# Rework of the GpSimd split and pooling arithmetic, of the reciprocal waits, and of the VectorE order in the attention score loop

A Trainium2 kernel in raw Bass, reviewed for correctness before it was run.

## The reference

~~~python
import jax, jax.numpy as jnp
from jax import lax
import numpy as np
D_MODEL = 1024
BATCH = 1
SEQ = 1024
DEPTH = 2
HEAD_DIM = 64
POOL_WIDTH = D_MODEL // 4
POOL_WINDOWS = (2, 4, 8, 16)
N_POOL_GROUPS = len(POOL_WINDOWS)
POOL_GC = POOL_WIDTH // N_POOL_GROUPS
ATTN_WIDTH = D_MODEL - POOL_WIDTH
N_ATTN_HEADS = ATTN_WIDTH // HEAD_DIM
DIL_PATTERNS = ((128, 1), (512, 4), (2048, 16))
HEADS_PER_PATTERN = N_ATTN_HEADS // len(DIL_PATTERNS)
ROT_DIM = HEAD_DIM // 4
ROPE_THETA = 500000.0
BLK = 128
D_FF = 4 * D_MODEL
PLE_DIM = 256
EPS = 1e-6
def rmsnorm(x, g):
    xf = x.astype(jnp.float32)
    y = xf * lax.rsqrt(jnp.mean(xf * xf, axis=-1, keepdims=True) + EPS)
    return (y * g.astype(jnp.float32)).astype(x.dtype)
def rotary_tables(positions, dtype):
    inv_freq = ROPE_THETA ** (-jnp.arange(0, ROT_DIM, 2, dtype=jnp.float32) / ROT_DIM)
    ang = positions.astype(jnp.float32)[..., None] * inv_freq
    return jnp.cos(ang)[:, :, None, :].astype(dtype), jnp.sin(ang)[:, :, None, :].astype(dtype)
def apply_partial_rotary(x, cos, sin):
    half = ROT_DIM // 2
    x1 = x[..., :half]
    x2 = x[..., half:ROT_DIM]
    rot = jnp.concatenate([x1 * cos - x2 * sin, x2 * cos + x1 * sin], axis=-1)
    return jnp.concatenate([rot, x[..., ROT_DIM:]], axis=-1)
def pool_mixer(u, w, scale):
    B, S, _ = u.shape
    ug = u.reshape(B, S, N_POOL_GROUPS, POOL_GC).astype(jnp.float32)
    c = lax.cumsum(ug, axis=1)
    c0 = jnp.pad(c, ((0, 0), (1, 0), (0, 0), (0, 0)))
    t = jnp.arange(S, dtype=jnp.int32)
    win = jnp.array(POOL_WINDOWS, dtype=jnp.int32)
    lo = jnp.maximum(t[:, None] + 1 - win[None, :], 0)
    c_lo = jnp.take_along_axis(c0, lo[None, :, :, None], axis=1)
    cnt = (t[:, None] + 1 - lo).astype(jnp.float32)
    y = ((c - c_lo) / cnt[None, :, :, None] - ug).astype(u.dtype)
    y = jnp.einsum('bsgc,gcd->bsgd', y, w).reshape(B, S, POOL_WIDTH)
    return y * scale
def dilated_window_attention(q, k, v, window, dil):
    B, S, H, Dh = q.shape
    steps = window // dil
    L = -(-S // (dil * BLK)) * BLK
    pad = L * dil - S
    nb = L // BLK
    def to_strided(a):
        a = jnp.pad(a, ((0, 0), (0, pad), (0, 0), (0, 0)))
        a = a.reshape(B, L, dil, H, Dh).transpose(0, 2, 1, 3, 4)
        return a.reshape(B, dil, nb, BLK, H, Dh)
    def with_prev(a):
        prev = jnp.pad(a[:, :, :-1], ((0, 0), (0, 0), (1, 0), (0, 0), (0, 0), (0, 0)))
        return jnp.concatenate([prev, a], axis=3)
    qs = to_strided(q)
    kb = with_prev(to_strided(k))
    vb = with_prev(to_strided(v))
    s = jnp.einsum('brnqhd,brnkhd->brnhqk', qs, kb,
                   preferred_element_type=jnp.float32) * (HEAD_DIM ** -0.5)
    qi = jnp.arange(nb)[:, None] * BLK + jnp.arange(BLK)[None, :]
    ki = jnp.arange(nb)[:, None] * BLK - BLK + jnp.arange(2 * BLK)[None, :]
    dist = qi[:, :, None] - ki[:, None, :]
    valid = (dist >= 0) & (dist <= steps) & (ki[:, None, :] >= 0)
    s = jnp.where(valid[None, None, :, None], s, -jnp.inf)
    m = jnp.max(s, axis=-1, keepdims=True)
    e = jnp.exp(s - m)
    l = jnp.sum(e, axis=-1, keepdims=True)
    o = jnp.einsum('brnhqk,brnkhd->brnqhd', e / l, vb.astype(jnp.float32))
    lse = (m + jnp.log(l))[..., 0]
    o = o.reshape(B, dil, L, H, Dh).transpose(0, 2, 1, 3, 4).reshape(B, L * dil, H, Dh)[:, :S]
    lse = lse.transpose(0, 1, 2, 4, 3).reshape(B, dil, L, H).transpose(0, 2, 1, 3)
    lse = lse.reshape(B, L * dil, H)[:, :S]
    return o, lse
def dilated_mixer(q, k, v):
    outs, lses = [], []
    for g, (window, dil) in enumerate(DIL_PATTERNS):
        sl = slice(g * HEADS_PER_PATTERN, (g + 1) * HEADS_PER_PATTERN)
        o, lse = dilated_window_attention(q[:, :, sl], k[:, :, sl], v[:, :, sl], window, dil)
        outs.append(o)
        lses.append(lse)
    wts = jax.nn.softmax(jnp.stack(lses, axis=0), axis=0)
    o = jnp.concatenate([outs[g] * wts[g][..., None] for g in range(len(DIL_PATTERNS))], axis=2)
    B, S = q.shape[0], q.shape[1]
    return o.reshape(B, S, ATTN_WIDTH).astype(q.dtype)
def first_inputs(seed: int = 0) -> dict:
    key = jax.random.key(seed)
    ks = jax.random.split(key, 16)
    f32 = jnp.float32
    n_in = POOL_WIDTH + 3 * ATTN_WIDTH
    return {
        "x": jax.random.normal(ks[0], (BATCH, SEQ, D_MODEL), f32),
        "p": jax.random.normal(ks[1], (DEPTH, BATCH, SEQ, PLE_DIM), f32),
        "positions": jnp.broadcast_to(jnp.arange(SEQ, dtype=jnp.int32), (BATCH, SEQ)),
        "norm1": 1.0 + 0.02 * jax.random.normal(ks[2], (DEPTH, D_MODEL), f32),
        "w_in": jax.random.normal(ks[3], (DEPTH, D_MODEL, n_in), f32) * D_MODEL ** -0.5,
        "pool_w": jax.random.normal(ks[4], (DEPTH, N_POOL_GROUPS, POOL_GC, POOL_GC), f32) * POOL_GC ** -0.5,
        "pool_scale": 1.0 + 0.02 * jax.random.normal(ks[5], (DEPTH, POOL_WIDTH), f32),
        "w_out": jax.random.normal(ks[6], (DEPTH, POOL_WIDTH + ATTN_WIDTH, D_MODEL), f32) * (POOL_WIDTH + ATTN_WIDTH) ** -0.5,
        "norm2": 1.0 + 0.02 * jax.random.normal(ks[7], (DEPTH, D_MODEL), f32),
        "w_up": jax.random.normal(ks[8], (DEPTH, D_MODEL, D_FF), f32) * D_MODEL ** -0.5,
        "w_down": jax.random.normal(ks[9], (DEPTH, D_FF, D_MODEL), f32) * D_FF ** -0.5,
        "norm3": 1.0 + 0.02 * jax.random.normal(ks[10], (DEPTH, D_MODEL), f32),
        "w_gate": jax.random.normal(ks[11], (DEPTH, D_MODEL, D_MODEL), f32) * D_MODEL ** -0.5,
        "w_ple": jax.random.normal(ks[12], (DEPTH, PLE_DIM, D_MODEL), f32) * PLE_DIM ** -0.5,
        "final_norm": 1.0 + 0.02 * jax.random.normal(ks[13], (D_MODEL,), f32),
    }
def first_block(x, p, positions, norm1, w_in, pool_w, pool_scale, w_out, norm2, w_up, w_down,
              norm3, w_gate, w_ple, final_norm):
    B, S, _ = x.shape
    cos, sin = rotary_tables(positions, x.dtype)
    h = x
    for i in range(DEPTH):
        hn = rmsnorm(h, norm1[i])
        z = hn @ w_in[i]
        u = z[..., :POOL_WIDTH]
        q, k, v = jnp.split(z[..., POOL_WIDTH:], 3, axis=-1)
        q = apply_partial_rotary(q.reshape(B, S, N_ATTN_HEADS, HEAD_DIM), cos, sin)
        k = apply_partial_rotary(k.reshape(B, S, N_ATTN_HEADS, HEAD_DIM), cos, sin)
        v = v.reshape(B, S, N_ATTN_HEADS, HEAD_DIM)
        pool_out = pool_mixer(u, pool_w[i], pool_scale[i])
        attn_out = dilated_mixer(q, k, v)
        h = h + jnp.concatenate([pool_out, attn_out], axis=-1) @ w_out[i]
        hn = rmsnorm(h, norm2[i])
        h = h + jnp.square(jax.nn.relu(hn @ w_up[i])) @ w_down[i]
        gate = jax.nn.sigmoid(rmsnorm(h, norm3[i]) @ w_gate[i])
        h = h + gate * (p[i] @ w_ple[i])
    return rmsnorm(h, final_norm)
DEPTH_2 = 1
ATT_HEAD_DIM = 64
D_ATT = D_MODEL // 2
N_ATT_HEADS = D_ATT // ATT_HEAD_DIM
D_CONV = D_MODEL // 2
N_CONV_GROUPS = 8
CONV_WIDTH = 31
Q_BLOCK = 128
LN_EPS = 1e-5
GATE_INIT_STD = 0.02
DEEPNORM_ALPHA = (2 * DEPTH_2) ** 0.25
DEEPNORM_BETA = (8 * DEPTH_2) ** -0.25
IN_WIDTHS = (D_ATT, D_ATT, D_ATT, D_ATT, D_CONV, D_CONV, D_CONV, D_MODEL, D_MODEL)
D_IN = sum(IN_WIDTHS)
def _split_points():
    pts, acc = [], 0
    for w in IN_WIDTHS[:-1]:
        acc += w
        pts.append(acc)
    return pts
def layer_norm(x, g, b):
    xf = x.astype(jnp.float32)
    mu = jnp.mean(xf, axis=-1, keepdims=True)
    var = jnp.mean(jnp.square(xf - mu), axis=-1, keepdims=True)
    return ((xf - mu) * lax.rsqrt(var + LN_EPS) * g + b).astype(x.dtype)
def stick_breaking_attention(q, k, v):
    S = q.shape[1]
    scale = ATT_HEAD_DIM ** -0.5
    outs = []
    for blk in range(S // Q_BLOCK):
        q0 = blk * Q_BLOCK
        q1 = q0 + Q_BLOCK
        qb = q[:, q0:q1]
        kb = k[:, :q1]
        vb = v[:, :q1]
        z = jnp.einsum('bthd,bshd->bhts', qb, kb).astype(jnp.float32) * scale
        t_pos = q0 + jnp.arange(Q_BLOCK)[:, None]
        s_pos = jnp.arange(q1)[None, :]
        causal = s_pos < t_pos
        log_fail = jnp.where(causal, jax.nn.log_sigmoid(-z), 0.0)
        later = lax.cumsum(log_fail, axis=3, reverse=True) - log_fail
        w = jnp.where(causal, jnp.exp(jax.nn.log_sigmoid(z) + later), 0.0)
        outs.append(jnp.einsum('bhts,bshd->bthd', w.astype(vb.dtype), vb))
    return jnp.concatenate(outs, axis=1)
def causal_depthwise_conv(u, w, b):
    C = u.shape[-1]
    up = jnp.pad(u, ((0, 0), (CONV_WIDTH - 1, 0), (0, 0)))
    out = lax.conv_general_dilated(up, w[:, None, :].astype(u.dtype), window_strides=(1,), padding='VALID',
                                   dimension_numbers=('NWC', 'WIO', 'NWC'), feature_group_count=C)
    return out + b
def hybrid_layer(x, w_in, b_in, conv_w, conv_b, conv_ln_g, conv_ln_b,
                 w_att_proj, w_conv_proj, b_conv_proj, w_out, ln_g, ln_b):
    B, S, _ = x.shape
    u = jnp.einsum('bsd,de->bse', x, w_in) + b_in
    q, k, v, z_att, glu_a, glu_b, z_conv, g_att, g_conv = jnp.split(u, _split_points(), axis=-1)
    heads = lambda t: t.reshape(B, S, N_ATT_HEADS, ATT_HEAD_DIM)
    att = stick_breaking_attention(heads(q), heads(k), heads(v)).reshape(B, S, D_ATT)
    att_branch = jnp.einsum('bsc,cd->bsd', att * jax.nn.silu(z_att), w_att_proj)
    c = glu_a * jax.nn.sigmoid(glu_b)
    c = causal_depthwise_conv(c, conv_w, conv_b)
    c = jax.nn.silu(layer_norm(c, conv_ln_g, conv_ln_b))
    conv_branch = jnp.einsum('bsc,cd->bsd', c * jax.nn.silu(z_conv), w_conv_proj) + b_conv_proj
    merged = jax.nn.sigmoid(g_att) * att_branch + jax.nn.sigmoid(g_conv) * conv_branch
    y = jnp.einsum('bsd,de->bse', merged, w_out)
    return layer_norm(DEEPNORM_ALPHA * x + y, ln_g, ln_b)
def second_inputs(seed: int = 0) -> dict:
    key = jax.random.key(seed)
    ks = jax.random.split(key, 13)
    L, D = DEPTH_2, D_MODEL
    nrm = lambda k, shape, s: jax.random.normal(k, shape, jnp.float32) * s
    x = nrm(ks[0], (BATCH, SEQ, D), 1.0)
    col_scale = jnp.ones((D_IN,), jnp.float32).at[2 * D_ATT:3 * D_ATT].set(DEEPNORM_BETA)
    w_in = nrm(ks[1], (L, D, D_IN), D ** -0.5) * col_scale
    b_in = nrm(ks[2], (L, D_IN), GATE_INIT_STD)
    conv_w = nrm(ks[3], (L, CONV_WIDTH, D_CONV), CONV_WIDTH ** -0.5)
    conv_b = nrm(ks[4], (L, D_CONV), GATE_INIT_STD)
    conv_ln_g = 1.0 + nrm(ks[5], (L, D_CONV), GATE_INIT_STD)
    conv_ln_b = nrm(ks[6], (L, D_CONV), GATE_INIT_STD)
    w_att_proj = nrm(ks[7], (L, D_ATT, D), D_ATT ** -0.5 * DEEPNORM_BETA)
    w_conv_proj = nrm(ks[8], (L, D_CONV, D), D_CONV ** -0.5 * DEEPNORM_BETA)
    b_conv_proj = nrm(ks[9], (L, D), GATE_INIT_STD)
    w_out = nrm(ks[10], (L, D, D), D ** -0.5 * DEEPNORM_BETA)
    ln_g = 1.0 + nrm(ks[11], (L, D), GATE_INIT_STD)
    ln_b = nrm(ks[12], (L, D), GATE_INIT_STD)
    return {'x': x, 'w_in': w_in, 'b_in': b_in, 'conv_w': conv_w, 'conv_b': conv_b,
            'conv_ln_g': conv_ln_g, 'conv_ln_b': conv_ln_b, 'w_att_proj': w_att_proj,
            'w_conv_proj': w_conv_proj, 'b_conv_proj': b_conv_proj, 'w_out': w_out,
            'ln_g': ln_g, 'ln_b': ln_b}
def second_block(x, w_in, b_in, conv_w, conv_b, conv_ln_g, conv_ln_b,
              w_att_proj, w_conv_proj, b_conv_proj, w_out, ln_g, ln_b):
    for l in range(DEPTH_2):
        x = hybrid_layer(x, w_in[l], b_in[l], conv_w[l], conv_b[l], conv_ln_g[l], conv_ln_b[l],
                         w_att_proj[l], w_conv_proj[l], b_conv_proj[l], w_out[l], ln_g[l], ln_b[l])
    return x
_first_inputs = second_inputs
def second_inputs(seed=0):
    import zlib
    import numpy as np
    out = dict(_first_inputs(seed))
    spreads = {}
    factors = {'b_in': 8.0,
     'conv_b': 8.0,
     'conv_ln_g': 8.0,
     'conv_ln_b': 8.0,
     'b_conv_proj': 8.0,
     'ln_g': 2.829,
     'ln_b': 2.887}
    for name, (base, spread) in spreads.items():
        noise = np.random.default_rng([zlib.crc32(name.encode()), seed]).standard_normal(out[name].shape)
        drawn = base * np.exp(spread * noise) if base else spread * noise
        out[name] = __import__('jax').numpy.asarray(drawn.astype(out[name].dtype))
    for name, factor in factors.items():
        out[name] = (out[name] * factor).astype(out[name].dtype)
    return out
_narrow_inputs = second_inputs
def second_inputs(seed=0):
    out = dict(_narrow_inputs(seed))
    wider = {'conv_ln_g': 6.31, 'conv_ln_b': 6.52, 'ln_g': 3.18, 'ln_b': 3.18}
    for name, times in wider.items():
        mean = out[name].mean()
        out[name] = (mean + times * (out[name] - mean)).astype(out[name].dtype)
    return out
def setup_inputs(seed=0):
    out = dict(first_inputs(seed))
    for name, value in second_inputs(seed + 1).items():
        if name != "x":
            out[name + "_2"] = value
    return out
def reference(
    x, p, positions, norm1, w_in, pool_w, pool_scale, w_out, norm2, w_up, w_down, norm3, w_gate,
    w_ple, final_norm, w_in_2, b_in_2, conv_w_2, conv_b_2, conv_ln_g_2, conv_ln_b_2,
    w_att_proj_2, w_conv_proj_2, b_conv_proj_2, w_out_2, ln_g_2, ln_b_2,
):
    x = first_block(
        x, p, positions, norm1, w_in, pool_w, pool_scale, w_out, norm2, w_up, w_down, norm3,
        w_gate, w_ple, final_norm,
    )
    return second_block(
        x, w_in_2, b_in_2, conv_w_2, conv_b_2, conv_ln_g_2, conv_ln_b_2, w_att_proj_2,
        w_conv_proj_2, b_conv_proj_2, w_out_2, ln_g_2, ln_b_2,
    )
_drawn_inputs = setup_inputs
def setup_inputs(seed=0):
    import zlib
    import numpy as np
    out = dict(_drawn_inputs(seed))
    spreads = {}
    factors = {'norm1': 4.762,
     'pool_scale': 5.034,
     'norm3': 200.0,
     'norm2': 8.0,
     'p': 4.289,
     'w_gate': 6.149,
     'w_ple': 4.282}
    for name, (base, spread) in spreads.items():
        noise = np.random.default_rng([zlib.crc32(name.encode()), seed]).standard_normal(out[name].shape)
        drawn = base * np.exp(spread * noise) if base else spread * noise
        out[name] = __import__('jax').numpy.asarray(drawn.astype(out[name].dtype))
    for name, factor in factors.items():
        out[name] = (out[name] * factor).astype(out[name].dtype)
    return out
~~~

## The kernel before

This version passed the check below.

Parts that the change does not touch are left out, as marked.

~~~python
import math
import numpy as np
import concourse.bass as bass
from concourse import mybir
F32 = mybir.dt.float32
F32R = mybir.dt.float32r
I32 = mybir.dt.int32
ALU = mybir.AluOpType
ACT = mybir.ActivationFunctionType
P = 128
KC = 8
S = 1024
HALF = 512
ROUND = 12582912.0
TWO_PI = 2.0 * math.pi
PI_A = 6.28125
PI_B = float(np.float32(np.round((TWO_PI - PI_A) * 2 ** 20) / 2 ** 20))
PI_C = float(np.float32(TWO_PI - PI_A - PI_B))
BIG = 1.0e30
W_IN, W_OUT, FFN, GATE = 0, 20, 28, 92
PANELS = 108
BLOCKS = 4
HN1, CAT, HN2, HID, PLE, HN3 = 0, 8, 16, 24, 56, 58
SOURCES = 66
COMBINE = 14
ROTARY_STEPS, FFN_STEPS = 24, 8
STEPS = ROTARY_STEPS + BLOCKS * FFN_STEPS
TABLE_SIN, TABLE_COS = 8, 10
UNITS = 32
GROUPS = 3
GLU, QKV, Z_ATT, G_ATT, Z_CONV, G_CONV, W_OUT2, PANELS2 = 0, 8, 20, 24, 40, 44, 60, 68
XN, ATT, CONV, MERGED = 0, 8, 12, 16
TAPS = 31
# ... lines 34 to 41 left out
SMALL = 11
CAP = 40.0
TILES = [(hd, half, kb, max(0, kb * P - half * HALF)) for hd in range(8) for half in range(2)
         for kb in range(4 * half + 3, -1, -1)]
DIAGONAL = [kb // 4 == half for _, half, kb, _ in TILES]
FIRST = [kb == 4 * half + 3 for _, half, kb, _ in TILES]
LAST = [kb == 0 for _, _, kb, _ in TILES]
GROUP = [2 * hd + half for hd, half, _, _ in TILES]
# ... lines 50 to 73 left out
def two_blocks(nc, x, p, positions, norm1, w_in, pool_w, pool_scale, w_out, norm2, w_up, w_down,
# ... lines 75 to 77 left out
    DEPTH = norm1.shape[0]
    N1, S1 = DEPTH * PANELS, DEPTH * SOURCES
    L1 = DEPTH * 3
    D = x.shape[2]
    SCALE = 64 ** -0.5
    ALPHA = 2 ** 0.25
    cursor = [-(-nc.sbuf_base // 64) * 64]
    def place(name, shape, dt=F32, at=None):
        size = 4 * int(np.prod(shape[1:]))
        offset = cursor[0] if at is None else at
        if at is None:
            cursor[0] += -(-size // 32) * 32
        return nc.alloc_sbuf_tensor_at(name, shape, dt, offset=offset)
    TILE = 4 * S
# ... lines 92 to 98 left out
    Q_lo = place("Q_lo", [P, KC, S], F32R)
    w_raw = place("w_raw", [P, 2, KC, P])
    w_hi = place("w_hi", [P, 2, KC, P], F32R)
    w_lo = place("w_lo", [P, 2, KC, P], F32R)
    at_rstd = cursor[0]
# ... lines 104 to 109 left out
    ident = place("ident", [P, P])
    ones = place("ones", [P, P])
    swap = place("swap", [P, P])
    at_mask = cursor[0]
# ... lines 114 to 120 left out
    rate = place("rate", [P, 1])
    small = place("small", [P, 8])
    first16 = place("first16", [P, 2, 16])
    row_max = place("row_max", [P, GROUPS, 8, 4])
# ... lines 125 to 167 left out
    ring = [nc.alloc_psum_tensor(f"ring{i}", [P, S], F32) for i in range(2)]
    aux = [nc.alloc_psum_tensor(f"aux{i}", [P, S], F32) for i in range(2)]
# ... lines 170 to 177 left out
    consts_made = sem("consts_made")
    w_hi_ready = sem("w_hi_ready")
    w_ready = sem("w_ready")
    mix_step = sem("mix_step")
    panel_done = sem("panel_done")
    x_turned = sem("x_turned")
    stat_done = sem("stat_done")
    swapped = sem("swapped")
    v_turned = sem("v_turned")
    scored = sem("scored")
    probs_turned = sem("probs_turned")
    attended = sem("attended")
    rows_turned = sem("rows_turned")
    pooled = sem("pooled")
    weights_spread = sem("weights_spread")
    p_turned = sem("p_turned")
    slot_free = sem("slot_free")
    x_taken = sem("x_taken")
    table_step = sem("table_step")
    dve_step = sem("dve_step")
    summed = sem("summed")
    rstd_ready = sem("rstd_ready")
    rotated = sem("rotated")
    source_ready = sem("source_ready")
    masked = sem("masked")
    max_ready = sem("max_ready")
    probs_taken = sem("probs_taken")
    dve_weighed = sem("dve_weighed")
    mix_done = sem("mix_done")
    combined = sem("combined")
    gated = sem("gated")
    sin_done = sem("sin_done")
    hi_ready = sem("hi_ready")
    squared = sem("squared")
    root_done = sem("root_done")
    v_taken = sem("v_taken")
    exped = sem("exped")
    attn_taken = sem("attn_taken")
    rows_taken = sem("rows_taken")
    shares_exped = sem("shares_exped")
    sigmoided = sem("sigmoided")
    normed = sem("normed")
    glued = sem("glued")
# ... lines 221 to 245 left out
    N = dict(panels=PANELS, sources=SOURCES, norms=3, squares=24)
# ... lines 247 to 260 left out
    def _(sp):
# ... lines 262 to 274 left out
        assert len(small_loads) == SMALL
        def panel(n, slot, src, kc=KC):
            sp.wait_ge(w_ready, n)
            sp.dma_start(w_raw[:, slot, 0:kc], src).then_inc(raw_loaded[slot], 16)
        with sp.Fori(0, DEPTH) as l:
            N0 = l * PANELS
# ... lines 281 to 300 left out
            for f in range(8):
                panel(N0 + GATE + 2 * f - 1, 0, w_gate_d[l][:, :, f * P:(f + 1) * P])
                panel(N0 + GATE + 2 * f, 1, w_ple_d[l][:, :, f * P:(f + 1) * P], 2)
        for dst, src in small_loads:
            sp.dma_start(dst, src).then_inc(small_loaded, 16)
        w_in2_d = w_in_2[0].rearrange("(k q) f -> q k f", q=P)
        w_ap_d = w_att_proj_2[0].rearrange("(k q) f -> q k f", q=P)
        w_cp_d = w_conv_proj_2[0].rearrange("(k q) f -> q k f", q=P)
        w_out2_d = w_out_2[0].rearrange("(k q) f -> q k f", q=P)
        def panel2(m, src, f, kc=KC):
            panel(N1 + m - 1, m % 2, src[:, :, f * P:(f + 1) * P], kc)
        for f in range(4):
            panel2(GLU + 2 * f, w_in2_d, 16 + f)
# ... lines 314 to 334 left out
    def _(pool):
# ... lines 336 to 340 left out
        step(g.memset(pool_bd[:], 0.0))
        step(g.memset(small[:, 3:4], 1e-5))
        g.memset(small[:, 0:1], 1e-6).then_inc(consts_made, 1)
        step(g.memset(ident[:], 0.0))
        step(g.affine_select(out=ident[:], in_=ident[:], compare_op=ALU.not_equal, fill=1.0, base=0, pattern=[[-1, P]], channel_multiplier=1))
        step(g.memset(ones[:], 1.0))
        step(g.memset(mask[:], 0.0))
        step(g.affine_select(out=mask[:, 0], in_=mask[:, 0], compare_op=ALU.is_ge, fill=-BIG, base=0, pattern=[[1, P]], channel_multiplier=-1))
# ... lines 349 to 352 left out
        for d in (-8, 8):
            for e in range(2):
                lo = 64 * e + (0 if d > 0 else 8)
                step(g.affine_select(out=swap[:, lo:lo + 8], in_=swap[:, lo:lo + 8], compare_op=ALU.not_equal, fill=1.0,
                                     base=-(lo + d), pattern=[[-1, 8]], channel_multiplier=1))
        step(g.memset(head_rows[:], 0.0))
        for i in range(2):
            step(g.affine_select(out=head_rows[:, i].rearrange("p (e m) -> p e m", e=2), in_=head_rows[:, i].rearrange("p (e m) -> p e m", e=2),
                                 compare_op=ALU.not_equal, fill=1.0, base=-2 * i, pattern=[[-1, 2], [0, 64]], channel_multiplier=1))
        for c in range(2):
            for e in range(2):
                w = (2, 4, 8, 16)[2 * c + e]
                step(g.memset(small[64 * e:64 * e + 64, 1 + c:2 + c], 1.0 / w))
                for t in range(16):
                    ins = g.memset(first16[64 * e:64 * e + 64, c, t:t + 1], 1.0 / min(t + 1, w))
                step(ins)
        g.memset(neg_max[:], 0.0).then_inc(consts_made, 1)
        before = made.n
        def split(n, used, nth, slot, kc=KC):
            pool.wait_ge(raw_loaded[slot], nth)
            pool.wait_ge(panel_done, used)
            g.tensor_scalar(w_hi[:, slot, 0:kc], w_raw[:, slot, 0:kc], 1.0, None, ALU.mult).then_inc(w_hi_ready, 1)
            pool.wait_ge(w_hi_ready, n + 1)
            g.tensor_tensor(w_lo[:, slot, 0:kc], w_raw[:, slot, 0:kc], w_hi[:, slot, 0:kc].bitcast(F32), ALU.subtract).then_inc(w_ready, 1)
        MIX = 19
        with pool.Fori(0, DEPTH) as l:
            N0, R0 = l * PANELS, l * (PANELS * 8)
            def layer_split(f, b=0, kc=KC):
                split(N0 + b * 16 + f, N0 + b * 16 + max(f - 1, 0), R0 + b * 128 + 16 * (f // 2 + 1), f % 2, kc)
            for f in range(10):
                layer_split(f)
            made.at(before + l * MIX)
            pool.wait_ge(slot_free, N0 + 2)
            pool.wait_ge(v_turned, l * 6 + 2)
            def window(dst, src, w, part=slice(0, P)):
                step(g.tensor_copy(dst[part, 0:w], src[part, 0:w]))
                step(g.tensor_tensor(dst[part, w:S], src[part, w:S], src[part, 0:S - w], ALU.add))
            a, bb = mix[:, 0], mix[:, 1]
            top, low = slice(64, P), slice(0, 64)
            for c in range(2):
                window(a, pool_u[:, c], 1)
                if c == 1:
                    window(bb, a, 2)
                    window(a, bb, 4)
                window(bb, a, 2 if c == 0 else 8, top)
                step(g.tensor_copy(bb[low, :], a[low, :]))
                step(g.tensor_scalar(a[:, 16:S], bb[:, 16:S], small[:, 1 + c:2 + c], None, ALU.mult))
                step(g.tensor_tensor(a[:, 0:16], bb[:, 0:16], first16[:, c], ALU.mult))
                last = g.tensor_tensor(pool_u[:, c], a, pool_u[:, c], ALU.subtract)
                if c == 0:
                    step(last)
            last.then_inc(mix_done, 1)
            assert made.n == MIX
            for f in range(10, FFN):
                layer_split(f)
            with pool.Fori(0, BLOCKS) as b:
                for f in range(16):
                    layer_split(FFN + f, b)
            for f in range(8):
                layer_split(GATE + 2 * f)
                layer_split(GATE + 2 * f + 1, kc=2)
        def split2(m, kc=KC):
            split(N1 + m, N1 + m - 1, N1 * 8 + 16 * (m // 2 + 1), m % 2, kc)
        pool.wait_ge(attn_taken, DEPTH * GROUPS * UNITS // 2)
        g.memset(neg_tri[:], -1.0).then_inc(tri_made, 1)
# ... lines 418 to 434 left out
    def _(pe):
        t = nc.tensor
        pe.wait_ge(consts_made, 2)
        def product(slot, src_hi, src_lo, kc, ready):
            for k in range(kc):
                pe.wait_ge(source_ready, ready + k + 1)
                for half in range(2):
                    cols = slice(half * HALF, half * HALF + HALF)
                    o = ring[slot][:, cols]
                    t.matmul(o, w_hi[:, slot, k], src_hi[:, k, cols], start=(k == 0), stop=False)
                    t.matmul(o, w_hi[:, slot, k], src_lo[:, k, cols], start=False, stop=False)
                    mm = t.matmul(o, w_lo[:, slot, k], src_hi[:, k, cols], start=False, stop=(k == kc - 1))
            return mm
        def panel(n, used, slot, src_hi, src_lo, ready, kc=KC):
            pe.wait_ge(w_ready, n + 1)
            pe.wait_ge(slot_free, used)
            product(slot, src_hi, src_lo, kc, ready).then_inc(panel_done, 1)
        def sum_squares(sumsq, n_summed, root):
            pe.wait_ge(summed, n_summed)
            pe.wait_ge(root_done, root)
            for half in range(2):
                mm = t.matmul(aux[0][:, half * HALF:half * HALF + HALF], ones[:], sumsq[:, half * HALF:half * HALF + HALF], start=True, stop=True)
            mm.then_inc(stat_done, 1)
        pe.wait_ge(x_loaded, 16 * 8)
# ... lines 459 to 465 left out
        with pe.Fori(0, DEPTH) as l:
            N0, S0 = l * PANELS, l * SOURCES
            A0 = l * (GROUPS * UNITS)
            def layer_panel(f, src_hi, src_lo, source, b=0, kc=KC):
                panel(N0 + b * 16 + f, N0 + b * 16 + max(f - 1, 0), f % 2, src_hi, src_lo, S0 + (b * 8 if source == HID else 0) + source, kc)
            def exchange(g, i):
                pe.wait_ge(slot_free, N0 + 2 + 6 * g + i + 1)
# ... lines 473 to 484 left out
            def attention(g):
                A = A0 + g * UNITS
# ... lines 487 to 489 left out
                for s in range(UNITS + 3):
                    if s < UNITS:
# ... lines 492 to 497 left out
                        t.matmul(o, qk[rows_, c, j * P:j * P + P], qk[rows_, 2 + c, first * P:(j + 1) * P],
                                 start=True, stop=True).then_inc(scored, 1)
                    u = s - 2
                    if 0 <= u < UNITS:
# ... lines 502 to 505 left out
                        for b in range(2 if has_prev(g, j) else 1):
                            mm = t.transpose(ring[1][:, HALF * (u % 2) + b * P:HALF * (u % 2) + b * P + P],
                                             tmp[:, 256 * (u % 2) + b * P:256 * (u % 2) + b * P + P], ident[:])
                        mm.then_inc(probs_turned, 1)
                    u = s - 3
                    if 0 <= u < UNITS:
# ... lines 512 to 581 left out
            for f in range(8):
                if f < 2:
                    pe.wait_ge(source_ready, S0 + PLE + 2)
                layer_panel(GATE + 2 * f, Q_hi, Q_lo, HN3)
                layer_panel(GATE + 2 * f + 1, P_hi, P_lo, PLE, kc=2)
        def panel2(m, src_hi, src_lo, source, kc=KC):
            panel(N1 + m, N1 + m - 1, m % 2, src_hi, src_lo, S1 + source, kc)
        sum_squares(sumsq_P, 8 + 24 * DEPTH, L1)
        for m in range(QKV):
            panel2(m, P_hi, P_lo, XN)
# ... lines 592 to 603 left out
        pe.wait_ge(v2_taken, 4)
        def z_bank(i, col):
            return ring[i % 4 // 2][:, HALF * (i % 2) + col:HALF * (i % 2) + HALF]
        for s in range(len(TILES) + 3):
            i = s
            if i < len(TILES):
                hd, half, kb, col = TILES[i]
                e = slice(64 * (hd % 2), 64 * (hd % 2) + 64)
                if i >= 4:
                    pe.wait_ge(z_weighed, i - 3)
                t.matmul(z_bank(i, col), k2[e, hd // 2, kb * P:kb * P + P], q2[e, hd // 2, half * HALF + col:half * HALF + HALF],
                         start=True, stop=True).then_inc(z_scored, 1)
            i = s - 2
            if 0 <= i < len(TILES):
                hd, half, kb, col = TILES[i]
                if DIAGONAL[i]:
                    pe.wait_ge(z_soft_cut, sum(DIAGONAL[:i]) + 1)
# ... lines 621 to 629 left out
            if 0 <= i < len(TILES):
# ... lines 631 to 638 left out
                t.matmul(aux[0][e, HALF * (GROUP[i] % 2) + col:HALF * (GROUP[i] % 2) + HALF], v2[:, hd // 2, kb, e], stick[:, i % 2, col:],
                         start=FIRST[i], stop=True, skip_group_check=True).then_inc(z_attended, 1)
        def ln_sum(src, n):
            pe.wait_ge(ln_step, n)
            for half in range(2):
# ... lines 644 to 670 left out
    def _(act):
# ... lines 672 to 680 left out
        def root(n_stat, n_rstd):
            act.wait_ge(stat_done, n_stat)
            a.activation(rstd[:], aux[0][:], ACT.Sqrt, scale=1.0 / D, bias=small[:, 0:1]).then_inc(root_done, 1)
        for k in range(KC):
            square(k, (x_taken, k + 1), k)
        with act.Fori(0, DEPTH) as l:
            N0, S0 = l * PANELS, l * SOURCES
            A0 = l * (GROUPS * UNITS)
            def scaled(dst, gain):
                for k in range(KC):
                    a.activation(dst[:, k], h[:, k], ACT.Copy, scale=gain[:, k:k + 1]).then_inc(hi_ready, 1)
            act.wait_ge(gains_loaded, (l + 1) * (16 * 8))
            act.wait_ge(panel_done, N0)
# ... lines 694 to 696 left out
            for g in range(GROUPS):
# ... lines 698 to 702 left out
                A = A0 + g * UNITS
                def take_outputs(pair):
                    c, j = pair // 8, pair % 8
                    act.wait_ge(attended, A + 2 * pair + 2)
                    dst = attn[:, 2 * g + c]
                    if g == 0:
                        dst = dst[:, j * P:j * P + P]
                    elif g == 1:
                        dst = in_pattern(dst, 1)[:, j // 2, j % 2]
                    else:
                        dst = in_pattern(dst, 2)[:, 2 * j:2 * j + 2]
                    src = aux[0][:, HALF * (pair % 2):HALF * (pair % 2) + P]
                    if g == 2:
                        src = src.rearrange("p (r i) -> p r i", r=2)
                    a.activation(dst, src, ACT.Copy).then_inc(attn_taken, 1)
                for u in range(UNITS):
                    c, j, e = u // 16, u // 2 % 8, u % 2
# ... lines 720 to 732 left out
            for i, where in enumerate((aux[0], aux[1], ring[0], ring[1], aux[0], aux[1])):
                act.wait_ge(rows_turned, l * 6 + i + 1)
                g = i % 3
                src, dst = where[0:4, :], rows[0:4, i]
                src = like_pattern(src, g)
                a.activation(in_pattern(dst, g), src, ACT.Copy).then_inc(rows_taken, 1)
            for g in range(GROUPS):
                act.wait_ge(combined, l * COMBINE + 2 + g + 1)
# ... lines 741 to 744 left out
            for f in range(8):
                square(f, (slot_free, N0 + W_OUT + f + 1), l * 24 + 8 + f)
            act.wait_ge(rstd_ready, l * 3 + 1)
            act.wait_ge(weights_spread, (l + 1) * 6)
            root(l * 3 + 2, l * 3 + 1)
# ... lines 750 to 769 left out
        act.wait_ge(panel_done, N1)
        root(L1 + 1, L1)
        for k in range(KC):
            act.wait_ge(normed, k + 1)
            a.activation(P_hi[:, k], h[:, k], ACT.Copy).then_inc(hi_ready, 1)
        def gate(m, col, func):
            act.wait_ge(slot_free, N1 + m)
            act.wait_ge(panel_done, N1 + m + 1)
            a.activation(tmp[:], ring[m % 2][:], func, bias=bias2[:, col:col + 1]).then_inc(slot_free, 1)
        act.wait_ge(small_loaded, 16 * SMALL)
        for f in range(4):
# ... lines 781 to 813 left out
        for f in range(4):
            gate(Z_ATT + f, 12 + f, ACT.Silu)
            branch_high(f, ATT)
        def ln_square(k, src, n):
            act.wait_ge(ln_step, n)
            a.activation(aux[1][:], src, ACT.Square).then_inc(ln_squared, 1)
        def ln_deviation(n, width):
            act.wait_ge(ln_summed, n)
            a.activation(rstd[:], aux[1][:], ACT.Sqrt, scale=1.0 / width, bias=small[:, 3:4]).then_inc(ln_root, 1)
        for f in range(8):
            gate(G_ATT + 2 * f, 28 + f, ACT.Sigmoid)
# ... lines 825 to 847 left out
    def _(dve):
# ... lines 849 to 854 left out
        step(t_step, v.tensor_copy(pos[:], pos_int[:]))
        step(t_step, v.tensor_scalar(ang[:], pos[:], rate[:, 0:1], None, ALU.mult))
        step(t_step, v.tensor_scalar(turns[:], ang[:], 1.0 / TWO_PI, ROUND, ALU.mult, ALU.add))
        step(t_step, v.tensor_scalar(turns[:], turns[:], -ROUND, None, ALU.add))
        for part in (PI_A, PI_B, PI_C):
            step(t_step, v.scalar_tensor_tensor(ang[:], turns[:], -part, ang[:], ALU.mult, ALU.add))
        step(t_step, v.tensor_scalar(ang[:], ang[:], float(np.nextafter(np.float32(math.pi), np.float32(0))), -float(np.nextafter(np.float32(math.pi), np.float32(0))), ALU.min, ALU.max))
        assert t_step.n == TABLE_SIN
# ... lines 863 to 879 left out
                add_squares(sumsq_P, k - 1, k, k - 1)
        add_squares(sumsq_P, 7, 8, 7)
        dve.wait_ge(sin_done, 2)
        dve.wait_ge(x_taken, KC)
        with dve.Fori(0, DEPTH) as l:
            N0, S0 = l * PANELS, l * SOURCES
            A0 = l * (GROUPS * UNITS)
            d_step.at(l * STEPS)
            def low_parts(hi, lo, gain, source, stat):
                for k in range(KC):
                    dve.wait_ge(hi_ready, S0 + source + k + 1)
                    if k == KC - 1:
                        dve.wait_ge(stat_done, stat)
                    v.scalar_tensor_tensor(lo[:, k], h[:, k], gain[:, k:k + 1], hi[:, k].bitcast(F32), ALU.mult, ALU.subtract)\
                        .then_inc(source_ready, 1)
            def invert_rms(n):
                dve.wait_ge(root_done, n)
                v.reciprocal(rstd[:], rstd[:]).then_inc(rstd_ready, 1)
                dve.wait_ge(rstd_ready, n)
            def low_part(lo, hi, src, source):
                dve.wait_ge(hi_ready, S0 + source + 1)
                v.tensor_tensor(lo, src, hi.bitcast(F32), ALU.subtract).then_inc(source_ready, 1)
            dve.wait_ge(gains_loaded, (l + 1) * (16 * 8))
            dve.wait_ge(panel_done, N0)
            dve.wait_ge(gated, l * 8)
            dve.wait_ge(summed, l * 24 + 8)
            low_parts(P_hi, P_lo, gains[:, 0], HN1, l * 3 + 1)
            invert_rms(l * 3 + 1)
            for f in range(2):
                dve.wait_ge(panel_done, N0 + f + 1)
                v.tensor_tensor(pool_u[:, f], ring[f][:], rstd[:], ALU.mult).then_inc(slot_free, 1)
            for g in range(GROUPS):
                if g == 1:
                    dve.wait_ge(mix_done, l + 1)
                for i in range(6):
                    n = 2 + 6 * g + i
                    dve.wait_ge(panel_done, N0 + n + 1)
                    dst = qk[:, i] if i < 4 else v_feat[:, i - 4]
                    v.tensor_tensor(like_pattern(dst, g), in_pattern(ring[n % 2][:], g), in_pattern(rstd[:], g), ALU.mult)\
                        .then_inc(slot_free, 1)
                    if 1 <= i <= 4:
                        c = i - 1
                        dve.wait_ge(swapped, l * 12 + 4 * g + c + 1)
                        v.tensor_tensor(like_pattern(tmp[:], g), like_pattern(aux[1][:], g), in_pattern(rope_s[:], g), ALU.mult)\
                            .then_inc(dve_step, 1)
                        v.tensor_tensor(like_pattern(qk[:, c], g), like_pattern(qk[:, c], g), in_pattern(rope_c[:], g), ALU.mult)\
                            .then_inc(dve_step, 1)
                        d_step.n += 2
                        d_step.wait(dve)
                        v.tensor_tensor(qk[:, c], qk[:, c], tmp[:], ALU.add).then_inc(rotated, 1)
                A = A0 + g * UNITS
                dve.wait_ge(rotated, l * 12 + 4 * g + 4)
                def take_probs(u):
                    n = 2 * P if has_prev(g, u // 2 % 8) else P
                    dve.wait_ge(probs_turned, A + u + 1)
                    if u >= 2:
                        dve.wait_ge(attended, A + u - 1)
                    v.tensor_copy(tmp[:, HALF + 256 * (u % 2):HALF + 256 * (u % 2) + n], ring[1][:, HALF * (u % 2):HALF * (u % 2) + n])\
                        .then_inc(probs_taken, 1)
                for u in range(UNITS):
                    c, j, e = u // 16, u // 2 % 8, u % 2
                    col = row_max[:, g, j, 2 * c + e:2 * c + e + 1]
                    n = 2 * P if has_prev(g, j) else P
                    m = mask[:].rearrange("p b k -> p (b k)")[:, 2 * P - n:2 * P] if g < 2 else mask_pair[:]
                    dve.wait_ge(scored, A + u + 1)
                    if u >= 2:
                        dve.wait_ge(probs_turned, A + u - 1)
                    v.tensor_tensor_reduce(out=tmp[:, 256 * (u % 2):256 * (u % 2) + n], in0=ring[0][:, HALF * (u % 2):HALF * (u % 2) + n],
                                           in1=m, scale=1.0, scalar=-3.0e38, op0=ALU.add, op1=ALU.max, accum_out=col).then_inc(masked, 1)
                    dve.wait_ge(masked, A + u + 1)
                    v.tensor_scalar(neg_max[:, u % 2:u % 2 + 1], col, -SCALE, None, ALU.mult).then_inc(max_ready, 1)
                    if u >= 2:
                        take_probs(u - 2)
                take_probs(UNITS - 2)
                take_probs(UNITS - 1)
            dve.wait_ge(panel_done, N0 + 20)
            for c in range(2):
                dve.wait_ge(hi_ready, S0 + CAT + c + 1)
                v.scalar_tensor_tensor(P_lo[:, c], ring[c][:], pool_gain[:, c:c + 1], P_hi[:, c].bitcast(F32), ALU.mult, ALU.subtract)\
                    .then_inc(source_ready, 1)
            C = Tally(combined)
            C.at(l * COMBINE)
            def comb(ins, last=True):
                C.signal(ins)
                if last:
                    C.wait(dve)
            r = [rows[0:4, i] for i in range(6)]
            top = rstd[0:4, :]
            dve.wait_ge(rows_taken, l * 6 + 3)
            comb(v.tensor_tensor(top, r[0], r[1], ALU.max))
            comb(v.tensor_tensor(top, top, r[2], ALU.max))
# ... lines 971 to 983 left out
                dve.wait_ge(weights_spread, l * 6 + i + 1)
                v.tensor_tensor(attn[:, i], aux[i % 2][:], attn[:, i], ALU.mult).then_inc(dve_weighed, 1)
                if i >= 1:
                    low_part(P_lo[:, 1 + i], P_hi[:, 1 + i], attn[:, i - 1], CAT + 1 + i)
            low_part(P_lo[:, 7], P_hi[:, 7], attn[:, 5], CAT + 7)
            def residual(n, f):
                dve.wait_ge(panel_done, n + 1)
                v.tensor_tensor(h[:, f], ring[f % 2][:], h[:, f], ALU.add).then_inc(slot_free, 1)
            for f in range(8):
                residual(N0 + W_OUT + f, f)
                if f >= 1:
                    add_squares(sumsq_Q, f - 1, l * 24 + 8 + f, l * 24 + 8 + f - 1)
            add_squares(sumsq_Q, 7, l * 24 + 16, l * 24 + 15)
            dve.wait_ge(slot_free, N0 + FFN)
            low_parts(Q_hi, Q_lo, gains[:, 1], HN2, l * 3 + 2)
            invert_rms(l * 3 + 2)
            assert d_step.n == ROTARY_STEPS
            def up(b, f):
                dve.wait_ge(panel_done, N0 + b * 16 + (FFN + f + 1))
                v.scalar_tensor_tensor(tmp[:], ring[f % 2][:], 0.0, rstd[:], ALU.max, ALU.mult).then_inc(slot_free, 1)
                dve.wait_ge(slot_free, N0 + b * 16 + (FFN + f + 1))
                at = l * STEPS + ROTARY_STEPS + b * FFN_STEPS
                v.tensor_tensor(tmp[:], tmp[:], tmp[:], ALU.mult).then_inc(dve_step, 1)
                dve.wait_ge(dve_step, at + f + 1)
                dve.wait_ge(hi_ready, S0 + b * 8 + (HID + f + 1))
                v.tensor_tensor(P_lo[:, f], tmp[:], P_hi[:, f].bitcast(F32), ALU.subtract).then_inc(source_ready, 1)
                dve.wait_ge(source_ready, S0 + b * 8 + (HID + f + 1))
            with dve.Fori(0, BLOCKS - 1) as b:
                for f in range(8):
                    up(b, f)
                for f in range(8):
                    residual(N0 + b * 16 + (FFN + 8 + f), f)
                dve.wait_ge(slot_free, N0 + b * 16 + (FFN + 16))
            for f in range(8):
                up(BLOCKS - 1, f)
            for f in range(8):
                residual(N0 + (GATE - 8 + f), f)
                if f >= 1:
                    add_squares(sumsq_Q, f - 1, l * 24 + 16 + f, l * 24 + 16 + f - 1)
            add_squares(sumsq_Q, 7, l * 24 + 24, l * 24 + 23)
            dve.wait_ge(slot_free, N0 + GATE)
            for c in range(2):
                low_part(P_lo[:, c], P_hi[:, c], ring[c][:], PLE + c)
            dve.wait_ge(p_turned, (l + 1) * 2)
            low_parts(Q_hi, Q_lo, gains[:, 2], HN3, l * 3 + 3)
            invert_rms(l * 3 + 3)
            for f in range(8):
                dve.wait_ge(panel_done, N0 + GATE + 2 * f + 1)
                if f >= 1:
                    dve.wait_ge(gated, l * 8 + f)
                v.tensor_tensor(tmp[:], ring[0][:], rstd[:], ALU.mult).then_inc(slot_free, 1)
                dve.wait_ge(sigmoided, l * 8 + f + 1)
                dve.wait_ge(panel_done, N0 + GATE + 2 * f + 2)
                v.tensor_tensor(tmp[:], ring[1][:], tmp[:], ALU.mult).then_inc(slot_free, 1)
                dve.wait_ge(slot_free, N0 + GATE + 2 * f + 2)
                v.tensor_tensor(h[:, f], h[:, f], tmp[:], ALU.add).then_inc(gated, 1)
                if f >= 1:
                    add_squares(sumsq_P, f - 1, l * 24 + 24 + f, l * 24 + 24 + f - 1)
            add_squares(sumsq_P, 7, l * 24 + 32, l * 24 + 31)
        dve.wait_ge(const_loaded, 16 * 3)
        dve.wait_ge(gated, 8 * DEPTH)
        invert_rms(L1 + 1)
        def low_part2(lo, hi, src, source):
            dve.wait_ge(hi_ready, S1 + source + 1)
            v.tensor_tensor(lo, src, hi.bitcast(F32), ALU.subtract).then_inc(source_ready, 1)
        for k in range(KC):
            v.scalar_tensor_tensor(h[:, k], h[:, k], final_gain[:, k:k + 1], rstd[:], ALU.mult, ALU.mult).then_inc(normed, 1)
            if k >= 1:
                dve.wait_ge(normed, k)
                low_part2(P_lo[:, k - 1], P_hi[:, k - 1], h[:, k - 1], XN + k - 1)
        dve.wait_ge(normed, KC)
        dve.wait_ge(stat_done, L1 + 1)
        low_part2(P_lo[:, 7], P_hi[:, 7], h[:, 7], XN + 7)
        dve.wait_ge(small_loaded, 16 * SMALL)
        dve.wait_ge(source_ready, S1 + 8)
        for f in range(4):
            dve.wait_ge(panel_done, N1 + GLU + 2 * f + 1)
            v.tensor_scalar(conv_in[:, f], ring[0][:], bias2[:, 16 + f:17 + f], None, ALU.add).then_inc(slot_free, 1)
            dve.wait_ge(slot_free, N1 + GLU + 2 * f + 1)
            dve.wait_ge(glued, f + 1)
            v.tensor_tensor(conv_in[:, f], conv_in[:, f], tmp[:], ALU.mult).then_inc(slot_free, 1)
# ... lines 1065 to 1077 left out
        for i in range(12):
            dve.wait_ge(panel_done, N1 + QKV + i + 1)
            if i < 8:
                dst = (q2 if i < 4 else k2)[:, i % 4]
                v.tensor_scalar(dst, ring[i % 2][:], bias2[:, i:i + 1], SCALE if i < 4 else 1.0, ALU.add, ALU.mult).then_inc(slot_free, 1)
            else:
                dve.wait_ge(v2_turned, i - 8)
                v.tensor_scalar(v2_feat[:], ring[i % 2][:], bias2[:, i:i + 1], None, ALU.add).then_inc(slot_free, 1)
            convolve(7)
        dve.wait_ge(slot_free, N1 + Z_ATT)
        later_sums = Tally(z_later)
        for s in range(len(TILES) + 2):
            i = s
            if i < len(TILES):
                dve.wait_ge(z_scored, i + 1)
                if i >= 4:
                    dve.wait_ge(z_summed, i - 3)
                    later_sums.wait(dve)
                col = TILES[i][3]
                v.tensor_scalar(soft[:, i % 4, col:], ring[i % 4 // 2][:, HALF * (i % 2) + col:HALF * (i % 2) + HALF], CAP, None, ALU.min).then_inc(z_capped, 1)
            i = s - 1
            if 0 <= i < len(TILES):
                dve.wait_ge(z_logged, i + 1)
                col = TILES[i][3]
                v.tensor_tensor(soft[:, i % 4, col:], ring[i % 4 // 2][:, HALF * (i % 2) + col:HALF * (i % 2) + HALF], soft[:, i % 4, col:], ALU.max).then_inc(z_soft, 1)
            i = s - 2
            if 0 <= i < len(TILES) and not LAST[i]:
                col = TILES[i][3]
                dve.wait_ge(z_soft, i + 1)
                if DIAGONAL[i]:
# ... lines 1108 to 1112 left out
                if FIRST[i]:
                    later_sums.signal(v.tensor_copy(new[:, col:], x_[:, col:]))
                else:
                    before = TILES[i - 1][3]
                    if before > col:
                        v.tensor_copy(new[:, col:before], x_[:, col:before])
                    later_sums.signal(v.tensor_tensor(new[:, before:], old[:, before:], x_[:, before:], ALU.add))
        def branch(m, f, src, source):
            dve.wait_ge(slot_free, N1 + m + 1)
            v.tensor_tensor(src[:, f], src[:, f], tmp[:], ALU.mult).then_inc(branched, 1)
            dve.wait_ge(branched, (f + 1) if source == ATT else 4 + f + 1)
            low_part2(branch_lo[:, f], branch_hi[:, f], src[:, f], source + f)
        dve.wait_ge(z_taken, 16)
        for f in range(4):
# ... lines 1127 to 1129 left out
        def ln_do(ins, wait=True):
            ln.signal(ins)
            if wait:
                ln.wait(dve)
        def centre(src, chunks, width, n):
            dve.wait_ge(ln_summed, n)
            ln_do(v.tensor_scalar(spare[:], aux[1][:], 1.0 / width, None, ALU.mult))
            for k in range(chunks):
                ln_do(v.tensor_tensor(src[:, k], src[:, k], spare[:], ALU.subtract), k == chunks - 1)
        def add_ln_squares(chunks, first, squares):
            for k in range(chunks):
# ... lines 1141 to 1205 left out
_INS = ["x", "p", "positions", "norm1", "w_in", "pool_w", "pool_scale", "w_out", "norm2", "w_up", "w_down", "norm3",
# ... lines 1207 to 1214 left out
def kernel(**inputs):
# ... lines 1216 to 1219 left out
    for name in _INS:
        a = np.ascontiguousarray(inputs[name])
        arrays[f"in_{name}"] = a
        args.append(nc.dram_tensor(f"in_{name}", a.shape, mybir.dt.from_np(a.dtype), kind="ExternalInput").ap())
    arrays["rates"] = rotary_rates()
    args.append(nc.dram_tensor("rates", (P, 1), F32, kind="ExternalInput").ap())
    out = nc.dram_tensor("out", (1, S, P * KC), F32, kind="ExternalOutput").ap()
# ... lines 1227 to 1230 left out
~~~

## The change

The change expresses the GpSimd copies and scalar multiplies of the weight split and the pool mixer as `tensor_tensor` products with ones or with a broadcast scale. It moves the wait on `rstd_ready` from `invert_rms` to the places that read `rstd`. In the attention loop VectorE now takes the probabilities of unit u-2 before it masks unit u, so one wait on `probs_turned` also covers the scores. The first two units of a group wait for their score and clear their maximum column before the reduction.

~~~diff
--- before.py
+++ after.py
@@ -198,8 +198,9 @@
     summed = sem("summed")
     rstd_ready = sem("rstd_ready")
     rotated = sem("rotated")
     source_ready = sem("source_ready")
+    cleared = sem("cleared")
     masked = sem("masked")
     max_ready = sem("max_ready")
     probs_taken = sem("probs_taken")
     dve_weighed = sem("dve_weighed")
@@ -367,12 +368,13 @@
                     ins = g.memset(first16[64 * e:64 * e + 64, c, t:t + 1], 1.0 / min(t + 1, w))
                 step(ins)
         g.memset(neg_max[:], 0.0).then_inc(consts_made, 1)
         before = made.n
+        one = ones[:, 0:1].rearrange("p (a b) -> p a b", a=1)
         def split(n, used, nth, slot, kc=KC):
             pool.wait_ge(raw_loaded[slot], nth)
             pool.wait_ge(panel_done, used)
-            g.tensor_scalar(w_hi[:, slot, 0:kc], w_raw[:, slot, 0:kc], 1.0, None, ALU.mult).then_inc(w_hi_ready, 1)
+            g.tensor_tensor(w_hi[:, slot, 0:kc], w_raw[:, slot, 0:kc], one.broadcast_to([P, kc, P]), ALU.mult).then_inc(w_hi_ready, 1)
             pool.wait_ge(w_hi_ready, n + 1)
             g.tensor_tensor(w_lo[:, slot, 0:kc], w_raw[:, slot, 0:kc], w_hi[:, slot, 0:kc].bitcast(F32), ALU.subtract).then_inc(w_ready, 1)
         MIX = 19
         with pool.Fori(0, DEPTH) as l:
@@ -384,9 +386,9 @@
             made.at(before + l * MIX)
             pool.wait_ge(slot_free, N0 + 2)
             pool.wait_ge(v_turned, l * 6 + 2)
             def window(dst, src, w, part=slice(0, P)):
-                step(g.tensor_copy(dst[part, 0:w], src[part, 0:w]))
+                step(g.tensor_tensor(dst[part, 0:w], src[part, 0:w], ones[part, 0:w], ALU.mult))
                 step(g.tensor_tensor(dst[part, w:S], src[part, w:S], src[part, 0:S - w], ALU.add))
             a, bb = mix[:, 0], mix[:, 1]
             top, low = slice(64, P), slice(0, 64)
             for c in range(2):
@@ -394,10 +396,10 @@
                 if c == 1:
                     window(bb, a, 2)
                     window(a, bb, 4)
                 window(bb, a, 2 if c == 0 else 8, top)
-                step(g.tensor_copy(bb[low, :], a[low, :]))
-                step(g.tensor_scalar(a[:, 16:S], bb[:, 16:S], small[:, 1 + c:2 + c], None, ALU.mult))
+                step(g.tensor_tensor(bb[low, :], a[low, :], ones[low, 0:1].broadcast_to([64, S]), ALU.mult))
+                step(g.tensor_tensor(a[:, 16:S], bb[:, 16:S], small[:, 1 + c:2 + c].broadcast_to([P, S - 16]), ALU.mult))
                 step(g.tensor_tensor(a[:, 0:16], bb[:, 0:16], first16[:, c], ALU.mult))
                 last = g.tensor_tensor(pool_u[:, c], a, pool_u[:, c], ALU.subtract)
                 if c == 0:
                     step(last)
@@ -894,9 +896,8 @@
                         .then_inc(source_ready, 1)
             def invert_rms(n):
                 dve.wait_ge(root_done, n)
                 v.reciprocal(rstd[:], rstd[:]).then_inc(rstd_ready, 1)
-                dve.wait_ge(rstd_ready, n)
             def low_part(lo, hi, src, source):
                 dve.wait_ge(hi_ready, S0 + source + 1)
                 v.tensor_tensor(lo, src, hi.bitcast(F32), ALU.subtract).then_inc(source_ready, 1)
             dve.wait_ge(gains_loaded, (l + 1) * (16 * 8))
@@ -905,8 +906,9 @@
             dve.wait_ge(summed, l * 24 + 8)
             low_parts(P_hi, P_lo, gains[:, 0], HN1, l * 3 + 1)
             invert_rms(l * 3 + 1)
             for f in range(2):
+                dve.wait_ge(rstd_ready, l * 3 + 1)
                 dve.wait_ge(panel_done, N0 + f + 1)
                 v.tensor_tensor(pool_u[:, f], ring[f][:], rstd[:], ALU.mult).then_inc(slot_free, 1)
             for g in range(GROUPS):
                 if g == 1:
@@ -940,17 +942,17 @@
                     c, j, e = u // 16, u // 2 % 8, u % 2
                     col = row_max[:, g, j, 2 * c + e:2 * c + e + 1]
                     n = 2 * P if has_prev(g, j) else P
                     m = mask[:].rearrange("p b k -> p (b k)")[:, 2 * P - n:2 * P] if g < 2 else mask_pair[:]
-                    dve.wait_ge(scored, A + u + 1)
                     if u >= 2:
-                        dve.wait_ge(probs_turned, A + u - 1)
+                        take_probs(u - 2)
+                    else:
+                        dve.wait_ge(scored, A + u + 1)
+                        v.memset(col, 0.0).then_inc(cleared, 1)
                     v.tensor_tensor_reduce(out=tmp[:, 256 * (u % 2):256 * (u % 2) + n], in0=ring[0][:, HALF * (u % 2):HALF * (u % 2) + n],
                                            in1=m, scale=1.0, scalar=-3.0e38, op0=ALU.add, op1=ALU.max, accum_out=col).then_inc(masked, 1)
                     dve.wait_ge(masked, A + u + 1)
                     v.tensor_scalar(neg_max[:, u % 2:u % 2 + 1], col, -SCALE, None, ALU.mult).then_inc(max_ready, 1)
-                    if u >= 2:
-                        take_probs(u - 2)
                 take_probs(UNITS - 2)
                 take_probs(UNITS - 1)
             dve.wait_ge(panel_done, N0 + 20)
             for c in range(2):
@@ -998,8 +1000,9 @@
             low_parts(Q_hi, Q_lo, gains[:, 1], HN2, l * 3 + 2)
             invert_rms(l * 3 + 2)
             assert d_step.n == ROTARY_STEPS
             def up(b, f):
+                dve.wait_ge(rstd_ready, l * 3 + 2)
                 dve.wait_ge(panel_done, N0 + b * 16 + (FFN + f + 1))
                 v.scalar_tensor_tensor(tmp[:], ring[f % 2][:], 0.0, rstd[:], ALU.max, ALU.mult).then_inc(slot_free, 1)
                 dve.wait_ge(slot_free, N0 + b * 16 + (FFN + f + 1))
                 at = l * STEPS + ROTARY_STEPS + b * FFN_STEPS
@@ -1027,8 +1030,9 @@
             dve.wait_ge(p_turned, (l + 1) * 2)
             low_parts(Q_hi, Q_lo, gains[:, 2], HN3, l * 3 + 3)
             invert_rms(l * 3 + 3)
             for f in range(8):
+                dve.wait_ge(rstd_ready, l * 3 + 3)
                 dve.wait_ge(panel_done, N0 + GATE + 2 * f + 1)
                 if f >= 1:
                     dve.wait_ge(gated, l * 8 + f)
                 v.tensor_tensor(tmp[:], ring[0][:], rstd[:], ALU.mult).then_inc(slot_free, 1)
@@ -1042,8 +1046,9 @@
             add_squares(sumsq_P, 7, l * 24 + 32, l * 24 + 31)
         dve.wait_ge(const_loaded, 16 * 3)
         dve.wait_ge(gated, 8 * DEPTH)
         invert_rms(L1 + 1)
+        dve.wait_ge(rstd_ready, L1 + 1)
         def low_part2(lo, hi, src, source):
             dve.wait_ge(hi_ready, S1 + source + 1)
             v.tensor_tensor(lo, src, hi.bitcast(F32), ALU.subtract).then_inc(source_ready, 1)
         for k in range(KC):
~~~

## The check

The check is the build for the chip, then a run in the instruction-level simulator with its race detector on. The run must end, and the outputs must be finite and agree with the reference within bounds. The ways it can end:

A. it passes
B. a data race: two accesses to the same memory (SBUF, PSUM or DRAM) that nothing orders, a PSUM bank conflict among them
C. a semaphore race: a wait that different increments can meet, or an increment or clear that is not ordered with a wait and can change what the wait sees
D. deadlock or hang: instructions wait on each other for ever, whether the build finds the cycle, the simulator stops, or the run times out
E. NaN or inf turns up in an output or on the way
F. wrong values: finite, but they differ from the reference by more than the check allows
G. a read of memory that was never written or still holds another tile's data, or an access out of bounds
H. the build refuses the kernel: no space, an operand or instruction that the hardware rules do not allow, or a check of the builder such as low-precision accumulation
I. the chip stops the program with an error

## The review, before the run

**Score loop, scores in `ring[0]`.** For u >= 2 the wait on `scored` is gone. `take_probs(u - 2)` waits for `probs_turned >= A + u - 1`. At step s = u, TensorE issues the score matmul of unit u first, then the transposes of unit u-2. The increment that brings `probs_turned` to A+u-1 therefore follows score u in TensorE order. The Trainium skill's tensor-engine page says matmuls complete in program order. The old code already relied on this, since `product` signals `panel_done` only on its last matmul while both halves are read. Safe.

**Score loop, reuse.** `tmp[:, 256 * (u % 2)...]` and `neg_max[:, u % 2]` are rewritten at u after unit u-2 was transposed. The same `probs_turned` value covers that. The score banks are still released by `masked`, and halves of `ring[0]` are separate 2 KiB banks.

**Deadlock.** Masking u now follows `take_probs(u - 2)`, which needs `attended >= A + u - 3`. TensorE does that attend (unit u-4) at step u-1, before the transposes of u-2 at step u. The old code already waited for those transposes before masking u, so no cycle is added. The last two `take_probs` calls still drain the loop.

**Score loop, the column `col`.** For u = 0 and 1, `v.memset(col, 0.0).then_inc(cleared, 1)` writes one column of `row_max`. The next VectorE instruction is `v.tensor_tensor_reduce(..., accum_out=col)`, which writes the same column. The memset increments `cleared` (2 per group, 6 per layer, 12 in all), but no visible or added line waits on it. The `scored` wait precedes the memset, and the `masked` wait follows the reduction. Only VectorE issue order stands between the two writes.

Elsewhere in the kernel VectorE does not rest on issue order for its own hazards:
- `up` ends with a wait on its own `source_ready` before `tmp` is rewritten.
- The gate loop waits on `gated` for the same reason.
- The stick-breaking loop has `later_sums.wait(dve)` exactly where `soft[:, i % 4]` is reused.

The skill's VectorE page also says the pipeline flush between operations does not fence data. A detector that demands a completed semaphore between two accesses on one engine will report this write-after-write pair. The final value would probably still be the maximum, since the zero is written first. This place deserves the least trust. What remains open is whether the detector accepts in-order writes on one engine.

**`rstd`.** Every first reader after `invert_rms` now waits: l*3+1 in the `pool_u` loop, l*3+2 in `up`, l*3+3 in the gate loop, L1+1 before the final norm. Nothing reads `rstd` between reciprocal and wait. Each reciprocal adds one and only VectorE increments, so the counts are right on both layer trips. Safe.

**GpSimd split.** `one` has shape [P, 1, 1] and broadcasts to [P, kc, P], matching the slices for kc = 8 and kc = 2. The product with 1.0 still rounds into the F32R `w_hi`. `g.tensor_tensor` already wrote F32R into `w_lo`. The waits on `raw_loaded`, `panel_done` and `w_hi_ready` are unchanged. `ones` was filled earlier under `step`, and `sum_squares` still reads it late. Safe if `broadcast_to` is accepted by the builder.

**GpSimd mixer.** `ones[part, 0:w]` needs at most 8 of 128 columns and starts on the same partition as its partners. The step count is 8 + 11 = 19, so `assert made.n == MIX` holds. Values equal the old copy and scale, with no new NaN source.

**Chances:** A 0.27, B 0.62, C 0.02, D 0.02, E 0.01, F 0.01, G 0.01, H 0.03, I 0.01.

Forecast: B

## The result

The version failed with a data race.

~~~text
RaceCondition: Single-core race (core 0)
WRITE(row_max_74) without proper synchronization with prior op WRITE(row_max_74) which is DVE instruction #56, but this WRITE is only synchronized with DVE instructions through #55.
Prior Instruction I-13414 : DVE Memset wait:S[scored]>=R[DVE_tmp_13411] out=[dt.float32@row_max_74_set:[[96, 128], [1, 1]]] mode=Const constant=0  update:S[cleared]++1
Current Instruction I-13415 : DVE TENSOR_TENSOR_REDUCE_ADD_MAX out=[dt.float32@tmp_58_set:[[1024, 128], [1, 128]], dt.float32@row_max_74_set:[[96, 128], [1, 1]]] in=[dt.float32@ring0_set:[[1024, 128], [1, 128]], dt.float32@mask_64_set+128:[[256, 128], [1, 128]], -300000000000000000000000000000000000000, 1] isa_opcode=174 verify=True op_name=TENSOR_TENSOR_REDUCE_ADD_MAX rd1_en=True subdim=0 shape=CustomDveShape.TTSS imm2=0.0 row=1 perf_max=0 stateful=False 
~~~

## The repair

A later version passed the same check. Against the failing version:

~~~diff
--- before.py
+++ after.py
@@ -941,19 +941,19 @@
                 for u in range(UNITS):
                     c, j, e = u // 16, u // 2 % 8, u % 2
                     col = row_max[:, g, j, 2 * c + e:2 * c + e + 1]
                     n = 2 * P if has_prev(g, j) else P
                     m = mask[:].rearrange("p b k -> p (b k)")[:, 2 * P - n:2 * P] if g < 2 else mask_pair[:]
                     if u >= 2:
                         take_probs(u - 2)
                     else:
                         dve.wait_ge(scored, A + u + 1)
-                        v.memset(col, 0.0).then_inc(cleared, 1)
+                        v.memset(neg_max[:, u:u + 1], 0.0).then_inc(cleared, 1)
                     v.tensor_tensor_reduce(out=tmp[:, 256 * (u % 2):256 * (u % 2) + n], in0=ring[0][:, HALF * (u % 2):HALF * (u % 2) + n],
                                            in1=m, scale=1.0, scalar=-3.0e38, op0=ALU.add, op1=ALU.max, accum_out=col).then_inc(masked, 1)
                     dve.wait_ge(masked, A + u + 1)
                     v.tensor_scalar(neg_max[:, u % 2:u % 2 + 1], col, -SCALE, None, ALU.mult).then_inc(max_ready, 1)
                 take_probs(UNITS - 2)
                 take_probs(UNITS - 1)
             dve.wait_ge(panel_done, N0 + 20)
             for c in range(2):
                 dve.wait_ge(hi_ready, S0 + CAT + c + 1)
~~~

## Why

**The fault.** Two adjacent VectorE instructions write the same bytes with no wait between them:

- `v.memset(col, 0.0).then_inc(cleared, 1)`
- `v.tensor_tensor_reduce(..., accum_out=col).then_inc(masked, 1)`

Both run for u = 0 and u = 1 of each group, because the memset sits in the `else` branch of `if u >= 2`. The only wait nearby, `dve.wait_ge(scored, A + u + 1)`, stands before the memset. It therefore says nothing about the memset's own completion. The memset raises `cleared`, but no printed line waits on that semaphore. The next wait, `dve.wait_ge(masked, A + u + 1)`, stands after the reduction and comes too late to separate the two writes.

**The message.** The tool names the memset as DVE instruction #56 and says the second write "is only synchronized with DVE instructions through #55". The gap is exactly one instruction: the one just in front.

The printed operands identify the unit. `row_max` carries no offset, so the column is g = 0, j = 0, 2c + e = 0, which is u = 0 of group 0. The other operands agree: the output is 128 wide, as for a unit without a previous block, and the mask offset is 2P - n = 256 - 128 = 128. The message does not name the trip of the layer loop. Only one report is printed, so u = 1 and the other groups are not named, but they contain the same pair.

**The repair.** It changes one line. `v.memset(col, 0.0)` becomes `v.memset(neg_max[:, u:u + 1], 0.0)`. The reduction does not read or write `neg_max`, so the two neighbours no longer share memory.

The memset now shares its column with the later `v.tensor_scalar(neg_max[:, u % 2:u % 2 + 1], col, ...)`. Between those two stands `dve.wait_ge(masked, A + u + 1)`. That count is raised by the reduction, which follows the memset on the same engine, and the passing run shows that the detector takes this as enough.

The new memset also has to come after earlier uses of `neg_max`. At a group boundary the `take_probs(UNITS - 1)` of the group before waits for `probs_turned` of all 32 units. The first fill by GpSimd is ordered by TensorE's `pe.wait_ge(consts_made, 2)` followed by the `scored` wait.

This cures the race on `row_max`, because the memset's write to it is gone. No value is lost. The reduction starts from `scalar=-3.0e38` and writes `col` itself, and the version before the change passed with no clear at all. The new memset's zeros are always overwritten by the `tensor_scalar`, so the instruction contributes no value, and `cleared` still has no waiter.

Two other repairs should serve: deleting the memset, or adding `dve.wait_ge(cleared, l * 6 + 2 * g + u + 1)` right after the memset, inside the `else` branch; for u >= 2 that count would not be reached in time. Neither was run.

The GpSimd products, the moved `rstd_ready` waits and the earlier `take_probs` are all unchanged in the version that passed, so none of them is a fault under this check.

## On a chip

This is not settled. The Trainium skill's page "VectorE: DVE Perf Modes" says the flush between VectorE operations does not make data visible, but what it measures is a stale read after a write, not two writes to one word landing in the wrong order. If the zero did land last, the row maximum of those units would be wrong; nothing shown demonstrates that.

## The review in hindsight

The review forecast B and placed it on the right pair. The deciding step was to list the waits around the new memset: "The `scored` wait precedes the memset, and the `masked` wait follows the reduction." With it went the notes that no visible or added line waits on `cleared` and that only issue order remained.

It supported the forecast with the kernel's own habits: places where VectorE waits on its own semaphore before reusing memory. That bore on the one question it left open, whether the detector accepts in-order writes on one engine. The message answers it for these two VectorE writes: it does not.

The parts it closed as safe, namely the dropped `scored` wait for u >= 2, the `rstd` counts, the GpSimd shapes and `MIX`, all stand unchanged in the version that passed.

It could have added that the clear was needless, since `scalar=-3.0e38` seeds the reduction and the earlier version had no clear. That would not have changed the forecast.

## What to carry to other kernels

When a change adds an instruction to one engine's stream, list the bytes it writes and look for a wait on its completion before the next instruction on that engine that touches them; the detector here rejected a write straight after a write on VectorE. An increment orders nothing until something waits on it, so search for the waiter of every new semaphore. For this detector, a wait on a later instruction of the same engine can cover an earlier one, as the `masked` wait does for the moved memset.
